# A change to a kernel

A Trainium2 kernel in Tile for eight cores. Each change is traced through the code before it is run; then its result is given, and at the end why.

## The inputs

From the reference program:

~~~python
D_MODEL = 1024
BATCH = 1
SEQ = 512
DEPTH = 2
DN_HEADS = 8
DN_HEAD_DIM = 128
DN_WIDTH = DN_HEADS * DN_HEAD_DIM
DN_CONV = 4
DN_CHUNK = 64
DA_HEADS = 12
DA_HEAD_DIM = 64
DA_WIDTH = DA_HEADS * DA_HEAD_DIM
DA_PATTERNS = ((128, 1), (512, 4), (2048, 16))
DA_BLOCK = 128
ALIBI_MAX_EXP = 8.0
D_FF = 2816
MACARON_WEIGHT = 0.5
NORM_EPS = 1e-6
N_ADA = 9
IN_SPLITS = (3 * DN_WIDTH, DN_WIDTH, DN_HEADS, DN_HEADS,
             DA_WIDTH, DA_WIDTH, DA_WIDTH, D_MODEL, D_MODEL)
IN_COLS = 3 * DN_WIDTH + DN_WIDTH + 2 * DN_HEADS + 3 * DA_WIDTH + 2 * D_MODEL
kernel_name = "hybrid_deltanet_dilated_attn_macaron_adaln"
_drawn_inputs = setup_float32
def setup_float32(seed: int = 0) -> dict:
    key = jax.random.key(0)
    ks = jax.random.split(key, 24)
    f32 = jnp.float32
    D = D_MODEL
    def nrm(k, shape, scale):
        return jax.random.normal(k, shape, f32) * scale
    x = nrm(ks[0], (BATCH, SEQ, D), 1.0)
    c = nrm(ks[1], (BATCH, D), 1.0)
    ada_w = nrm(ks[2], (DEPTH, D, N_ADA * D), 0.5 * D ** -0.5)
    ada_b = nrm(ks[3], (DEPTH, N_ADA * D), 0.02)
    ln_ffn1 = 1.0 + nrm(ks[4], (DEPTH, D), 0.02)
    ln_mix = 1.0 + nrm(ks[5], (DEPTH, D), 0.02)
    ln_ffn2 = 1.0 + nrm(ks[6], (DEPTH, D), 0.02)
    ffn1_wg = nrm(ks[7], (DEPTH, D, D_FF), D ** -0.5)
    ffn1_wu = nrm(ks[8], (DEPTH, D, D_FF), D ** -0.5)
    ffn1_wd = nrm(ks[9], (DEPTH, D_FF, D), D_FF ** -0.5)
    w_in = nrm(ks[10], (DEPTH, D, IN_COLS), D ** -0.5)
    conv_w = nrm(ks[11], (DEPTH, DN_CONV, 3 * DN_WIDTH), DN_CONV ** -0.5)
    a_log = jnp.log(jax.random.uniform(ks[12], (DEPTH, DN_HEADS), f32, 1.0, 16.0))
    dt = jnp.exp(jax.random.uniform(ks[13], (DEPTH, DN_HEADS), f32,
                                    math.log(1e-3), math.log(1e-1)))
    dt_bias = dt + jnp.log(-jnp.expm1(-dt))
    dn_norm = 1.0 + nrm(ks[14], (DEPTH, DN_HEAD_DIM), 0.02)
    w_a = nrm(ks[15], (DEPTH, DN_WIDTH, D), DN_WIDTH ** -0.5)
    w_b = nrm(ks[16], (DEPTH, DA_WIDTH, D), DA_WIDTH ** -0.5)
    w_o = nrm(ks[17], (DEPTH, D, D), D ** -0.5)
    ffn2_wg = nrm(ks[18], (DEPTH, D, D_FF), D ** -0.5)
    ffn2_wu = nrm(ks[19], (DEPTH, D, D_FF), D ** -0.5)
    ffn2_wd = nrm(ks[20], (DEPTH, D_FF, D), D_FF ** -0.5)
    final_norm = 1.0 + nrm(ks[21], (D,), 0.02)
    return {"x": x, "c": c, "ada_w": ada_w, "ada_b": ada_b,
            "ln_ffn1": ln_ffn1, "ln_mix": ln_mix, "ln_ffn2": ln_ffn2,
            "ffn1_wg": ffn1_wg, "ffn1_wu": ffn1_wu, "ffn1_wd": ffn1_wd,
            "w_in": w_in, "conv_w": conv_w, "a_log": a_log, "dt_bias": dt_bias,
            "dn_norm": dn_norm, "w_a": w_a, "w_b": w_b, "w_o": w_o,
            "ffn2_wg": ffn2_wg, "ffn2_wu": ffn2_wu, "ffn2_wd": ffn2_wd,
            "final_norm": final_norm}
def setup_float32(seed=0):
    import zlib
    import numpy as np
    out = dict(_drawn_inputs(seed))
    spreads = {}
    factors = {'ln_ffn1': 8.0, 'ln_mix': 8.0, 'ln_ffn2': 8.0, 'dn_norm': 8.0, 'final_norm': 2.75}
    for name, (base, spread) in spreads.items():
        noise = np.random.default_rng([zlib.crc32(name.encode()), seed]).standard_normal(out[name].shape)
        drawn = base * np.exp(spread * noise) if base else spread * noise
        out[name] = __import__('jax').numpy.asarray(drawn.astype(out[name].dtype))
    for name, factor in factors.items():
        out[name] = (out[name] * factor).astype(out[name].dtype)
    return out
def setup_inputs():
    return {k: jnp.asarray(v).astype(jnp.bfloat16) for k, v in setup_float32(0).items()}
~~~

## The kernel

This version passes the check below. Parts that the changes do not touch are left out, as marked.

~~~python
import ml_dtypes
import random
import numpy as np
from concourse import mybir, bass
BF = mybir.dt.bfloat16
F32 = mybir.dt.float32
HF = mybir.dt.float16
I32 = mybir.dt.int32
AF = mybir.ActivationFunctionType
ALU = mybir.AluOpType
AX = mybir.AxisListType
GROUPS = [list(range(8))]
CORES = ("core_a", "core_b", "hbm")
DEPTH = 2
SEARCH = 400
T = 256
NH = 2
TO = 32
EPS = 1e-6
RSQRT_MAGIC = 0x5F3759DF
L1_A, L1_B, L1_C = 0.11463525851192408, -3.5626643057106246, 8.61387020717565
RS_K, RS_B, RS_C = 4.997312533629441, -3.3343944204772953, 0.3755279533567447
LEVELS = (2, 4, 8, 16, 32, 64)
FT = ((0, 128), (128, 128), (256, 96))
def input_shard_spec():
    return {
        "ada_w": (None, None, CORES),
        "ffn1_wg": (None, None, CORES),
        "ffn1_wu": (None, None, CORES),
        "ffn1_wd": (None, CORES, None),
        "ffn2_wg": (None, None, CORES),
        "ffn2_wu": (None, None, CORES),
        "ffn2_wd": (None, CORES, None),
        "a_log": (None, CORES),
        "dt_bias": (None, CORES),
    }
def _const_f16():
    i = np.arange(128)[:, None]
    j = np.arange(128)[None, :]
    def lower(s):
        return (i // (2 * s) == j // (2 * s)) & ((i // s) % 2 == 1) & ((j // s) % 2 == 0)
    parts = [p.astype(np.float32) for p in ((i == j), (i <= j), (i > j))]
    parts.append(-lower(1).astype(np.float32))
    parts.append(-lower(1).T.astype(np.float32))
    for s in LEVELS:
        parts.append(-lower(s).T.astype(np.float32))
    return np.concatenate(parts, axis=1).astype(np.float16)
def _attn_bias():
    slopes = 2.0 ** (-8.0 * np.arange(1, 13) / 12.0)
    q = np.arange(128)[:, None]
    c = np.arange(512)[None, :]
    d = 384 + q - c
    mult = ((d >= 0) & (d <= 128)).astype(int) + ((d >= 0) & (d % 4 == 0)) + ((d >= 0) & (d % 16 == 0))
    lm = np.where(mult > 0, np.log(np.maximum(mult, 1)), -30000.0)
    out = np.zeros((8, 128, 2, 512), np.float32)
    for core in range(8):
        for s, h in enumerate((core, 8 + core // 2)):
            out[core, :, s, :] = (np.where(mult > 0, -slopes[h] * d, 0.0) + lm) * 8.0
    return out
class K:
    pass
TABLES = {AF.Tanh: (0, 1), AF.Silu: (1,), AF.Exp: (0,)}
TICK, TICK_PHASE = 3.4133, 8.7
LAT = {"PE": 0.2, "DVE": 0.13, "ACT": 0.16, "Pool": 0.15, "W": 2.0, "X": 0.37, "OUT": 0.0}
class Op:
    __slots__ = ("eng", "fn", "cost", "table", "preds", "succs", "prio", "start", "end", "est", "left", "xfer", "idx", "lead", "deg", "cols", "key")
def _span(ap):
    pat = ap.ap
    ps, pn = pat[0]
    off = ap.offset
    p0, c0 = (off // ps, off % ps) if ps else (0, off)
    c1 = c0 + sum((n - 1) * st for st, n in pat[1:]) + 1
    return (p0, p0 + pn, c0, c1)
class Program:
    def __init__(self):
        self.ops = []
        self.writes, self.reads, self.touch = {}, {}, {}
        self.pred = {}
        self.psum = set()
        self.avail = {}
        self.wops = []
        self.lead = 0.0
    def record(self, eng, fn, cost, outs, ins, table=None, xfer=0.0):
        o = Op()
        o.eng, o.fn, o.cost, o.table, o.xfer = eng, fn, cost, table, xfer
        o.preds, o.succs, o.prio, o.idx = {}, [], 0.0, len(self.ops)
        o.est, o.lead, o.cols = 0.0, self.lead, 0
        o.key = outs[0].tensor.name if outs else ""
        self.ops.append(o)
        def dep(j, raw):
            if j != o.idx:
                p = self.ops[j]
                lat = 0.0 if (p.eng == eng and (eng == "PE" or not raw)) else LAT[p.eng]
                if not raw:
                    lat = min(lat, 0.15)
                o.preds[j] = max(o.preds.get(j, 0.0), lat)
        def hit(x, y):
            return x[0] < y[1] and y[0] < x[1] and x[2] < y[3] and y[2] < x[3]
        for a in list(outs) + list(ins):
            n = a.tensor.name
            if n not in self.touch:
                self.touch[n] = []
                pr = self.pred.get(n)
                if pr is not None and eng != "W":
                    for j in self.touch.get(pr, ()):
                        dep(j, False)
        for a in ins:
            n, sp = a.tensor.name, _span(a)
            o.est = max(o.est, self.avail.get(n, 0.0))
            for j, q in self.writes.get(n, ()):
                if n in self.psum or hit(sp, q):
                    dep(j, True)
            if n in self.psum:
                for j, q in self.reads.get(n, ()):
                    if self.ops[j].eng != eng:
                        dep(j, True)
        for a in outs:
            n, sp = a.tensor.name, _span(a)
            for j, q in self.reads.get(n, ()):
                if n in self.psum or hit(sp, q):
                    dep(j, False)
            for j, q in self.writes.get(n, ()):
                if hit(sp, q) or (eng == "PE" and n in self.psum):
                    dep(j, False)
            if eng == "X":
                self.writes[n] = []
                self.reads[n] = []
        for a in ins:
            self.reads.setdefault(a.tensor.name, []).append((o.idx, _span(a)))
            self.touch[a.tensor.name].append(o.idx)
        for a in outs:
            self.writes.setdefault(a.tensor.name, []).append((o.idx, _span(a)))
            self.touch[a.tensor.name].append(o.idx)
        if eng == "W":
            self.wops.append((o, outs[0].tensor.name))
        return o
    def schedule(self):
        ops = self.ops
        for o, n in self.wops:
            pr = self.pred.get(n)
            if pr is not None:
                for j in self.touch.get(pr, ()):
                    if ops[j].eng != "W":
                        o.preds[j] = max(o.preds.get(j, 0.0), 0.2)
        for a, b in zip(self.wops, self.wops[1:]):
            b[0].preds.setdefault(a[0].idx, 0.0)
# ... lines 147 to 160 left out
        for j in reversed(order):
            o = ops[j]
            own = o.cost + (0.4 + o.xfer if o.eng == "X" else 0.0)
            o.prio = own + max([ops[k].prio + lat for k, lat in o.succs], default=0.0)
        best = None
        for lead in (0.0, 4.0, 6.0, 8.0, 10.0, 12.0, 16.0):
            pri = [o.prio + lead * o.lead for o in ops]
            for _ in range(6):
                m, st, en = self.simulate(pri)
                if best is None or m < best[0]:
                    best = (m, pri, st)
                pri = self.backward(en)
        rng = random.Random(7)
        groups = {}
        gid = [groups.setdefault(o.key, len(groups)) for o in ops]
        m, pri, st = best
        off = [0.0] * len(groups)
        for _ in range(SEARCH):
# ... lines 179 to 191 left out
    def backward(self, key):
        ops = self.ops
        left = [len(o.succs) for o in ops]
        est, tail, clk, ready = [0.0] * len(ops), [0.0] * len(ops), {}, {}
        for o in ops:
            if not o.succs:
                ready.setdefault(o.eng, []).append(o.idx)
        for _ in range(len(ops)):
            s0, eng = 1e9, None
            for e, lst in ready.items():
                if lst:
                    t = max(clk.get(e, 0.0), min([est[i] for i in lst]))
                    if t < s0:
                        s0, eng = t, e
            lst = ready[eng]
            i = max([i for i in lst if est[i] <= s0 + 0.02], key=lambda i: key[i])
            lst.remove(i)
            o, t = ops[i], max(s0, est[i])
            x = o.eng == "X"
            clk[eng] = t + (o.xfer if x else o.cost)
            tail[i] = t + o.cost + (0.3 + o.xfer if x else 0.0)
            for j, lat in o.preds.items():
                est[j] = max(est[j], tail[i] + lat)
                left[j] -= 1
                if left[j] == 0:
                    ready.setdefault(ops[j].eng, []).append(j)
        return tail
    def simulate(self, pri):
# ... lines 220 to 223 left out
        end = [0.0] * len(ops)
        clk = {}
        xclk = 0.0
        table = None
        cols = {}
        ready = {}
        for o in ops:
            if o.deg == 0:
                ready.setdefault(o.eng, []).append(o.idx)
        for _ in range(len(ops)):
            s0, e = 1e9, None
            for g, lst in ready.items():
                if lst:
                    t = max(clk.get(g, 0.0), min([est[i] for i in lst]))
                    if t < s0:
                        s0, e = t, g
# ... lines 240 to 243 left out
            elif e == "ACT":
                i = max(cand, key=lambda i: pri[i] - (4.0 if ops[i].table and table not in ops[i].table else 0.0))
            elif e == "W":
                i = min(cand)
# ... lines 248 to 250 left out
            o = ops[i]
            st = max(s0, est[i])
            cost = o.cost
            if o.table and table not in o.table:
                table = o.table[0]
                cost += 1.28
            if e == "PE":
                k = int((st + TICK_PHASE) / TICK)
                if cols.get(k - 1, 0) < 3060:
                    rate = 0.000833
                elif cols.get(k - 2, 0) < 3060:
                    rate = 0.000417
                else:
                    rate = 0.000513
                cost = max(0.025, o.cols * rate)
                cols[k] = cols.get(k, 0) + o.cols
            start[i] = st
            if e == "X":
                clk[e] = st + cost
                xclk = max(st + cost + 0.3, xclk) + o.xfer
                end[i] = xclk
            else:
                clk[e] = end[i] = st + cost
            for k, lat in o.succs:
                est[k] = max(est[k], end[i] + lat)
                left[k] -= 1
                if left[k] == 0:
                    ready.setdefault(ops[k].eng, []).append(k)
        return max(end), start, end
    def issue(self, on_table):
        table = None
        for o in self.schedule():
            if o.table and table not in o.table:
                table = o.table[0]
                on_table(table)
            if o.fn is not None:
                o.fn()
class Eng:
    def __init__(self, raw, name, prog):
        self._raw, self._name, self._prog = raw, name, prog
    def __getattr__(self, op):
        fn = getattr(self._raw, op)
        name, prog = self._name, self._prog
        def call(*args, **kw):
# ... lines 295 to 298 left out
            elif aps:
                outs.append(aps.pop(0))
            if kw.get("accum_out") is not None:
                outs.append(kw["accum_out"])
            ins = aps + [v for k, v in kw.items() if k not in ("out", "accum_out") and hasattr(v, "free_size")]
            n = outs[0].free_size()
            table = None
            if name == "PE":
                cost = max(0.025, n * 0.00042)
            elif name == "DVE":
                slow = any(a.dtype not in (HF, BF) or a.tensor.name in prog.psum for a in ins[:2] + outs[:1])
                per = 1.05 if slow else (0.26 if op in ("tensor_scalar", "tensor_copy") else 0.52)
                cost = 0.065 + n * per / 1000.0
            elif name == "ACT":
                cost = 0.05 + n * 0.84 / 1000.0 + (0.18 if len(outs) > 1 else 0.0)
                f = [a for a in args if not hasattr(a, "free_size") and a in TABLES]
                table = TABLES[f[0]] if f else None
            else:
                cost = 0.1 + n * 2.0 / 1000.0
            o = prog.record(name, lambda: fn(*args, **kw), cost, outs, ins, table)
            if name == "PE":
                o.cols = n
        return call
class Pool:
    def __init__(self, raw, bufs, prog, psum=False):
        self.raw, self.bufs, self.prog, self.psum, self.hist = raw, bufs, prog, psum, {}
    def tile(self, shape, dt, name, tag=None):
        t = self.raw.tile(shape, dt, name=name, tag=tag or name)
        nm = t[:].tensor.name
        if self.psum:
            self.prog.psum.add(nm)
        lst = self.hist.setdefault(tag or name, [])
        if len(lst) >= self.bufs:
            self.prog.pred[nm] = lst[-self.bufs]
        lst.append(nm)
        return t
def kernel(tc, ins, outs):
# ... lines 336 to 353 left out
    ):
        cp, wp, sp, s1 = Pool(cp_raw, 1, prog), Pool(wp_raw, 1, prog), Pool(sp_raw, 2, prog), Pool(s1_raw, 1, prog)
        pm0, pm1 = Pool(pm0_raw, 2, prog, True), Pool(pm1_raw, 2, prog, True)
        po0, po1, pa0, pa1 = [Pool(p, 1, prog, True) for p in (po0_raw, po1_raw, pa0_raw, pa1_raw)]
        V, S, PE, G = Eng(nc.vector, "DVE", prog), Eng(nc.scalar, "ACT", prog), Eng(nc.tensor, "PE", prog), Eng(nc.gpsimd, "Pool", prog)
        SY, SR = nc.sync, nc.scalar
        pools = {"m0": pm0, "m1": pm1, "o0": po0, "o1": po1, "a0": pa0, "a1": pa1}
        def bank(key, dt=F32):
            return pools[key].tile([128, 512 if dt == F32 else 1024], dt, name=key + {F32: "f", BF: "b", HF: "h"}[dt], tag=key)
        idt = cp.tile([128, 128], HF, name="idt")
        cst = cp.tile([128, 10 * 128], HF, name="cst")
        csm = cp.tile([8, 128], BF, name="csm")
        sm = cp.tile([48, 128], BF, name="smalls")
        sm2 = cp.tile([34, 128], BF, name="smalls2")
        ada_rows = [cp.tile([72, 128], BF, name=f"adab{l}") for l in range(DEPTH)]
        ahd = cp.tile([1, 4], BF, name="ahd")
        xin = wp.tile([TO, NH, 1024], BF, name="xin", tag="wd2")
        abias = cp.tile([128, 2, 512], F32, name="abias")
        chain = []
        def wload(out, in_, eff=1.0):
            d = SY.dma_start(out=out, in_=in_)
            depth = 6 if len(chain) < 18 else 3
            if len(chain) >= depth:
                tc.add_manual_dep(d.ins, chain[-depth].ins.name, mybir.DependencyInfo(mybir.DependencyClass.Sync, mybir.DependencyReason.DATA), reason="throttle")
            chain.append(d)
            prog.record("W", None, out.nbytes() / 360e3 / eff * 1.1, [out], [])
# ... lines 380 to 382 left out
        def load_ada(l):
            t = wp.tile([128, 8, 1152], BF, name="ada", tag="ada")
            for k in range(8):
                wload(t[:, k, :], ins["ada_w"][l][k * 128 : (k + 1) * 128, :])
            ada_t[l] = t
# ... lines 388 to 392 left out
        fin_row, dn_row, cv_row = 48, 56, 58
        def load_ln():
            for i, nm in enumerate(("ln_ffn1", "ln_mix", "ln_ffn2")):
                SY.dma_start(out=sm[16 * i : 16 * i + 16, :], in_=ins[nm][:, :].rearrange("l (a p) -> (l a) p", p=128))
        def load_small():
            SY.dma_start(out=sm2[0:8, :], in_=ins["final_norm"][:].rearrange("(a p) -> a p", p=128))
            SY.dma_start(out=sm2[8:10, :], in_=ins["dn_norm"][:, :])
            SY.dma_start(out=sm2[10:34, :], in_=ins["conv_w"][:, :, :].rearrange("l j (f c) -> (l j f) c", f=3)[:, bass.ds(pid * 128, 128)])
            SY.dma_start(out=ada_rows[1][:], in_=ins["ada_b"][1].rearrange("(g p) -> g p", p=128))
            SY.dma_start(out=ahd[0:1, 0:2], in_=ins["a_log"][:, :].rearrange("l o -> o l"))
            SY.dma_start(out=ahd[0:1, 2:4], in_=ins["dt_bias"][:, :].rearrange("l o -> o l"))
            SY.dma_start(out=cst[:], in_=cst_dram[:, 128:1408])
        W = {}
        def load_ffn(l, n):
            wg = wp.tile([128, 8, 352], BF, name=f"wg{l}{n}", tag=f"wg{n}")
            wu = wp.tile([128, 8, 352], BF, name=f"wu{l}{n}", tag=f"wu{n}")
            wd = wp.tile([128, 3, 1024], BF, name=f"wd{l}{n}", tag=f"wd{n}")
# ... lines 410 to 418 left out
        def load_mix(l, mid=None):
            win = wp.tile([128, 8, 1024], BF, name=f"win{l}", tag="win")
            wv = wp.tile([128, 8, 130], BF, name=f"wv{l}", tag="wv")
            src = ins["w_in"][l]
            def cols(dst, off, n):
                s = src[:, bass.ds(off, n)].rearrange("(k p) c -> p k c", p=128)
                if n > 64:
                    wload(dst[:, 0:4, :], s[:, 0:4, :], 0.5)
                    wload(dst[:, 4:8, :], s[:, 4:8, :], 0.5)
                else:
                    wload(dst, s, 0.5)
# ... lines 430 to 433 left out
            cols(wv[:, :, 129:130], pid + 4104, 1)
            if mid is not None:
                mid()
            cols(win[:, :, 384:512], pid * 128 + 3072, 128)
# ... lines 438 to 445 left out
        def load_out(l):
            wa = wp.tile([128, 8, 1024], BF, name=f"wa{l}", tag="wa")
            wb = wp.tile([128, 8, 1024], BF, name=f"wb{l}", tag="wb")
            wo = wp.tile([128, 8, 1024], BF, name=f"wo{l}", tag="ada")
# ... lines 450 to 472 left out
        identb = cp.tile([128, 128], BF, name="identb")
        V.tensor_copy(identb[:], ident)
        ones16 = cp.tile([128, 128], HF, name="ones16")
        V.memset(ones16[:], 1.0)
        ones = cp.tile([128, 128], BF, name="ones")
        V.memset(ones[:], 1.0)
        epst = cp.tile([128, 2, TO], BF, name="epst")
# ... lines 480 to 483 left out
        one1 = cp.tile([128, 2], F32, name="one1")
        V.memset(one1[:, 0:1], 1.0)
        V.memset(one1[:, 1:2], EPS)
        def lvl_mask(k):
            return cst[:, 256 + 128 * k : 384 + 128 * k]
        hT = [cp.tile([128, 8, TO], F32, name=f"h{h}") for h in range(NH)]
        smt = cp.tile([128, 272], F32, name="smt")
        ahc = cp.tile([128, 4], F32, name="ahc")
        cact = cp.tile([128, 8], HF, name="cact")
        col = lambda j: smt[:, j : j + 1]
        convd = [cp.tile([128, 12, 128], BF, name=f"convd{l}") for l in range(DEPTH)]
        dnh = [cp.tile([128, 1], F32, name=f"dnh{l}") for l in range(DEPTH)]
        def startup():
            pc = bank("m0", BF)
            PE.transpose(pc[:, 0:8], csm[:], identb[0:8, 0:8])
            S.activation(cact[:], pc[:, 0:8], AF.Silu)
            for h in range(NH):
                px = bank("m1", BF)
                for m in range(8):
                    PE.transpose(px[:, m * TO : (m + 1) * TO], xin[:, h, m * 128 : (m + 1) * 128], identb[0:TO, 0:TO])
                V.tensor_copy(hT[h][:].rearrange("p a b -> p (a b)"), px[:, 0 : 8 * TO])
            ptr = bank("m0", BF)
            PE.transpose(ptr[:, 128:200], ada_rows[0][:], identb[0:72, 0:72])
            PE.transpose(ptr[:, 0:48], sm[:], identb[0:48, 0:48])
            V.tensor_copy(smt[:, 128:200], ptr[:, 128:200])
            V.tensor_scalar(smt[:, 0:48], ptr[:, 0:48], 32.0 * RS_C, None, op0=ALU.mult)
        def late_consts():
            yield 3.0
            ptr = bank("a0", BF)
            PE.transpose(ptr[:, 0:34], sm2[:], identb[0:34, 0:34])
            PE.transpose(ptr[:, 72:144], ada_rows[1][:], identb[0:72, 0:72])
            V.tensor_scalar(smt[:, 48:56], ptr[:, 0:8], 32.0 * RS_C, None, op0=ALU.mult)
            V.tensor_copy(smt[:, 56:82], ptr[:, 8:34])
            V.tensor_copy(smt[:, 200:272], ptr[:, 72:144])
            pah = bank("a0")
            PE.matmul(pah[:, 0:4], ones[0:1, :], ahd[:], start=True, stop=True)
            V.tensor_copy(ahc[:], pah[:, 0:4])
            S.activation(ahc[:, 0:2], ahc[:, 0:2], AF.Exp)
            V.tensor_scalar(ahc[:, 0:2], ahc[:, 0:2], -1.0, None, op0=ALU.mult)
            for l in range(DEPTH):
                for j in range(4):
                    for f in range(3):
                        G.tensor_scalar(convd[l][:, f * 4 + j, :], identb[:], col(cv_row + (l * 4 + j) * 3 + f), None, op0=ALU.mult)
                    yield 0.5
                V.tensor_scalar(dnh[l][:], col(dn_row + l), 0.5 * RS_C, None, op0=ALU.mult)
        def exchange(stream, dst, src, **kw):
            def run():
                with tc.collective(replica_groups=GROUPS, shared_outs=[dst], sems=1, stream=stream) as cc:
                    inc = cc.remote_dma_broadcast_einops(dst, src, remote_sem=cc.sems[0], **kw)
                    cc.wait_inc(cc.sems[0], inc, acquire=[dst])
            prog.record("X", run, 0.25, [dst], [src], None, dst.nbytes() / 360e3)
        mods = {}
        def modulation(l):
            ada = ada_t[l]
            yield [ada]
            pm = bank("o1")
            for m in range(9):
                for k in range(8):
                    PE.matmul(pm[:, m : m + 1], ada[:, k, m * 128 : (m + 1) * 128], cact[:, k : k + 1], start=(k == 0), stop=(k == 7))
            snd = cp.tile([128, 9], F32, name=f"modsnd{l}")
            V.tensor_copy(snd[:], pm[:, 0:9])
            rcv = cp.tile([128, 8, 9], F32, name=f"modrcv{l}")
            exchange("mod", rcv[:], snd[:], repeat="R p f -> S p R f")
            yield [rcv]
            allm = cp.tile([128, 72], F32, name=f"modall{l}")
            V.tensor_tensor(allm[:], rcv[:].rearrange("p a b -> p (a b)"), smt[:, 128 + 72 * l : 200 + 72 * l], op=ALU.add)
            mod = K()
            mod.a, mod.sh, mod.g = [], [], []
            ag = cp.tile([128, 48], F32, name=f"modag{l}")
            shh = cp.tile([128, 24], HF, name=f"modsh{l}")
            for i, (nm, gs) in enumerate((("ln_ffn1", 16.0), ("ln_mix", 0.5), ("ln_ffn2", 16.0))):
                b = 24 * i
                r = lnrow[nm, l]
                V.scalar_tensor_tensor(ag[:, 8 * i : 8 * i + 8], allm[:, b + 8 : b + 16], 1.0, smt[:, r : r + 8], op0=ALU.add, op1=ALU.mult)
                V.tensor_scalar(ag[:, 24 + 8 * i : 32 + 8 * i], allm[:, b + 16 : b + 24], gs, None, op0=ALU.mult)
                V.tensor_copy(shh[:, 8 * i : 8 * i + 8], allm[:, b : b + 8])
                mod.a.append(ag[:, 8 * i : 8 * i + 8])
                mod.g.append(ag[:, 24 + 8 * i : 32 + 8 * i])
                mod.sh.append(shh[:, 8 * i : 8 * i + 8])
            mods[l] = mod
        def bc8(x):
            return x.unsqueeze(2).to_broadcast([128, 8, TO])
        def rsqrt(x, n, tag):
            y = s1.tile([128, n], F32, name="rs_y", tag="rsy" + tag)
            a = s1.tile([128, n], F32, name="rs_a", tag="rsa" + tag)
            V.tensor_scalar(y[:].bitcast(I32), x.bitcast(I32), -0.5, float(RSQRT_MAGIC), op0=ALU.mult, op1=ALU.add)
            V.tensor_tensor(a[:], y[:], y[:], op=ALU.mult)
            V.tensor_tensor(a[:], a[:], x, op=ALU.mult)
            V.scalar_tensor_tensor(a[:], a[:], RS_B, a[:], op0=ALU.add, op1=ALU.mult)
            V.scalar_tensor_tensor(y[:], a[:], RS_K, y[:], op0=ALU.add, op1=ALU.mult)
            return y
        ybuf = [cp.tile([128, 8, 8, TO], HF, name=f"ybuf{h}") for h in range(NH)]
        pbuf = ybuf
        oabuf = [cp.tile([128, 8, TO], HF, name=f"oabuf{h}") for h in range(NH)]
        obbuf = [cp.tile([128, 8, TO], HF, name=f"obbuf{h}") for h in range(NH)]
        gbuf = [cp.tile([128, 8, 2, TO], HF, name=f"gbuf{h}") for h in range(NH)]
        def yk(h, k):
            return ybuf[h][:, k, :, :].rearrange("p r t -> p (r t)")
        def normed(h, a, sh, y):
            sq = s1.tile([128, 8, TO], BF, name="sq", tag=f"sq{h}")
            S.activation(sq[:], hT[h][:], AF.Square)
            ha = s1.tile([128, 8, TO], F32, name="ha", tag=f"rtmp{h}")
# ... lines 586 to 588 left out
            for q in range(2):
                PE.matmul(ps[:, 0:TO], ones[:], epst[:, q, :], start=(q == 0), stop=False)
            for m in range(8):
                PE.matmul(ps[:, 0:TO], ones[:], sq[:, m, :], start=False, stop=(m == 7))
            yield [ps]
            r = rsqrt(ps[:, 0:TO], TO, f"n{h}")
            rb = r[:].unsqueeze(1).to_broadcast([128, 8, TO])
            if sh is None:
                V.tensor_tensor(y, ha[:], rb, op=ALU.mult)
            else:
                yt = s1.tile([128, 8, TO], HF, name="yt", tag=f"sq{h}")
                V.tensor_tensor(yt[:], ha[:], rb, op=ALU.mult)
                V.tensor_tensor(y, yt[:], bc8(sh), op=ALU.add)
        def norm(h, mod, kind):
            y = s1.tile([128, 8, TO], HF, name="ysnd", tag=f"ysnd{h}")
            yield from normed(h, mod.a[kind], mod.sh[kind], y[:])
            exchange(f"s{h}", ybuf[h][:], y[:], repeat="R p m t -> S p m R t")
            yield [ybuf[h]]
        def residual(h, psrc, g):
            tmp = s1.tile([128, 8, TO], F32, name="rtmp", tag=f"rtmp{h}")
            V.tensor_tensor(tmp[:], psrc.rearrange("p (m t) -> p m t", m=8), bc8(g), op=ALU.mult)
            V.tensor_tensor(hT[h][:], hT[h][:], tmp[:], op=ALU.add)
        def ffn(h, l, n, mod, kind):
            wg, wu, wd = W["ffn", l, n]
            yield from norm(h, mod, kind)
            act = s1.tile([128, 3, T], HF, name="act", tag=f"qkv{h}")
            yield [wg]
            for j, (c0, mt) in enumerate(FT):
                pg, pu = [bank(f"{b}{h}") for b in (("m", "m"), ("a", "o"), ("m", "m"))[j]]
                for k in range(8):
                    PE.matmul(pg[:mt, 0:T], wg[:, k, c0 : c0 + mt], yk(h, k), start=(k == 0), stop=(k == 7))
                t = s1.tile([128, T], F32, name="sil_t", tag=(f"tv{h}", f"zg{h}")[j % 2])
                S.activation(t[:mt], pg[:mt, 0:T], AF.Silu)
                yield [wu]
                for k in range(8):
                    PE.matmul(pu[:mt, 0:T], wu[:, k, c0 : c0 + mt], yk(h, k), start=(k == 0), stop=(k == 7))
                V.scalar_tensor_tensor(act[:mt, j, :], t[:mt], 1.0 / 32.0, pu[:mt, 0:T], op0=ALU.mult, op1=ALU.mult)
                yield None
            part = s1.tile([128, 8, 8, TO], HF, name="part", tag=f"P4{h}")
            yield [act, wd]
            for m in range(0, 8, 2):
                pd = bank(f"m{h}")
                for mm in range(2):
                    for j, (c0, kt) in enumerate(FT):
                        PE.matmul(pd[:, mm * T : (mm + 1) * T], wd[:kt, j, (m + mm) * 128 : (m + mm + 1) * 128], act[:kt, j, :], start=(j == 0), stop=(j == 2))
                for mm in range(2):
                    dst = part[:, :, m + mm, :]
                    srcv = pd[:, mm * T : (mm + 1) * T].rearrange("p (s t) -> p s t", s=8)
                    gc = mod.g[kind][:, m + mm : m + mm + 1]
                    if m in (2, 6):
                        S.activation(dst, srcv, AF.Copy, scale=gc)
                    else:
                        V.tensor_scalar(dst, srcv, gc, None, op0=ALU.mult)
                yield None
            yield [part]
            exchange(f"s{h}", pbuf[h][:], part[:], rearrange="R p S m t -> S p R m t")
            yield [pbuf[h]]
            pr = bank(f"m{h}")
            for r in range(8):
                PE.matmul(pr[:, 0:T], ident, pbuf[h][:, r, :, :].rearrange("p m t -> p (m t)"), start=(r == 0), stop=(r == 7))
            yield [pr]
            V.tensor_tensor(hT[h][:], hT[h][:], pr[:, 0:T].rearrange("p (m t) -> p m t", m=8), op=ALU.add)
        qz = [cp.tile([128, 2, T], HF, name=f"qz{h}") for h in range(NH)]
        for h in range(NH):
            G.memset(qz[h][64:128, 0, :], 0.0)
            G.memset(qz[h][0:64, 1, :], 0.0)
        mixc = {}
        for l in range(DEPTH):
            c = K()
            c.dg, c.dnh = convd[l], dnh[l]
            c.S = cp.tile([128, 128], F32, name=f"state{l}")
            c.Sb = None
            c.kT, c.vt, c.xin = [None, None], [None, None], [None, None]
            c.scan_done = [False, False]
            c.ybg, c.gates = [None, None], [None, None]
            mixc[l] = c
        def proj(pdst, win, h, m):
            for k in range(8):
                PE.matmul(pdst, win[:, k, m * 128 : (m + 1) * 128], yk(h, k), start=(k == 0), stop=(k == 7))
        def out_mm(pdst, w, rcv):
            for m in range(8):
                for r in range(8):
                    PE.matmul(pdst[:, m * TO : (m + 1) * TO], w[:, r, m * 128 : (m + 1) * 128], rcv[:, r, :], start=(r == 0), stop=(r == 7))
                if m % 2 == 1:
                    yield None
        def attention(h, l):
            win, wv, wa, wb, wo = W["mix", l]
            c = mixc[l]
            A = f"a{h}"
# ... lines 678 to 682 left out
            kT = cp.tile([128, T], HF, name="kT", tag=f"kT{h}")
# ... lines 684 to 687 left out
            for t in range(2):
                for k in range(8):
                    PE.matmul(pv[:, t * 128 : (t + 1) * 128], ybuf[h][:, k, 4 * t : 4 * t + 4, :].rearrange("p r t -> p (r t)"), wv[:, k, 0:128], start=(k == 0), stop=(k == 7))
            vt = cp.tile([128, 2, 128], HF, name="vt", tag=f"vt{h}")
            S.copy(vt[:].rearrange("p a b -> p (a b)"), pv[:, 0:256])
# ... lines 693 to 699 left out
            gsnd = s1.tile([128, 8, 2, TO], HF, name="gsnd", tag=f"pT{h}")
            S.activation(gsnd[:].rearrange("p s a t -> p a s t"), pga[:].rearrange("p (a s t) -> p a s t", a=2, s=8), AF.Tanh, scale=0.5)
            yield [gsnd]
            exchange(f"g{h}", gbuf[h][:], gsnd[:], rearrange="R p S a t -> S p R a t")
            if h == 1:
                while c.vt[0] is None:
                    yield 1.0
            ob = s1.tile([128, T], HF, name="ob", tag=f"ob{h}")
            for s in range(2):
                rows = slice(64 * s, 64 * s + 64)
                pT = s1.tile([128, 4, T], HF, name="pT", tag=f"pT{h}")
                for t in range(2):
# ... lines 712 to 718 left out
                    sc = s1.tile([128, 512], F32, name="sc", tag=f"sc{h}")
                    mx = s1.tile([128, 2], F32, name="mx", tag=f"mx{h}")
                    V.tensor_tensor_reduce(out=sc[:, :n], in0=pS_[:, :n], in1=abias[:, s, 384 - 128 * qi : 512], scale=0.125, scalar=-1e30, op0=ALU.add, op1=ALU.max, accum_out=mx[:, 0:1])
                    V.tensor_scalar(mx[:, 1:2], mx[:, 0:1], -1.0, None, op0=ALU.mult)
                    yield [mx]
                    p = s1.tile([128, 512], HF, name="p", tag=f"p{h}")
                    ls = s1.tile([128, 1], F32, name="ls", tag=f"ls{h}")
# ... lines 726 to 748 left out
            ybg = s1.tile([128, 8, TO], F32, name="ybg", tag=f"ybg{h}")
            V.scalar_tensor_tensor(ybg[:], gbuf[h][:, :, 1, :], 1.0, pyb[:, 0:T].rearrange("p (m t) -> p m t", m=8), op0=ALU.add, op1=ALU.mult)
            c.ybg[h] = ybg
        b2 = lambda m: m.unsqueeze(1).to_broadcast([128, 2, 128])
        def mixer(h, l, mod):
            win, wv, wa, wb, wo = W["mix", l]
            c = mixc[l]
            MB, OB = f"m{h}", f"o{h}"
            yield from norm(h, mod, 1)
            run(attention(h, l))
            yield [win]
            xq = cp.tile([128, 3, 3 + T], HF, name="xq", tag=f"xq{h}")
            if h == 0:
                V.memset(xq[:, :, 0:3], 0.0)
            else:
                while c.xin[0] is None:
                    yield 0.5
                V.tensor_copy(xq[:, :, 0:3], c.xin[0][:, :, T : T + 3])
# ... lines 767 to 774 left out
            for t in range(2):
                for k in range(8):
                    PE.matmul(pba[:, t * 2 : t * 2 + 2], ybuf[h][:, k, 4 * t : 4 * t + 4, :].rearrange("p r t -> p (r t)"), wv[:, k, 128:130], start=(k == 0), stop=(k == 7))
            ba = s1.tile([128, 2, 2], F32, name="ba", tag=f"ba{h}")
            V.tensor_copy(ba[:], pba[:, 0:4].rearrange("p (t c) -> p t c", t=2))
# ... lines 780 to 783 left out
            qkv = s1.tile([128, 3, T], HF, name="qkv", tag=f"qkv{h}")
            pc = bank(MB)
            for f in range(2):
                for j in range(4):
                    PE.matmul(pc[:, f * T : (f + 1) * T], c.dg[:, f * 4 + j, :], xq[:, f, j : j + T], start=(j == 0), stop=(j == 3))
            tt_ = s1.tile([128, 2, T], F32, name="ctanh", tag=f"c2{h}")
            S.activation(tt_[:].rearrange("p a b -> p (a b)"), pc[:], AF.Tanh, scale=0.5)
            V.scalar_tensor_tensor(qkv[:, 0:2, :].rearrange("p a b -> p (a b)"), tt_[:].rearrange("p a b -> p (a b)"), 1.0, pc[:], op0=ALU.add, op1=ALU.mult)
            pc2 = bank(OB)
            for j in range(4):
                PE.matmul(pc2[:, 0:T], c.dg[:, 8 + j, :], xq[:, 2, j : j + T], start=(j == 0), stop=(j == 3))
            tv = s1.tile([128, T], F32, name="tv", tag=f"tv{h}")
            S.activation(tv[:], pc2[:, 0:T], AF.Tanh, scale=0.5)
            V.scalar_tensor_tensor(qkv[:, 2, :], tv[:], 1.0, pc2[:, 0:T], op0=ALU.add, op1=ALU.mult)
            beta = s1.tile([128, 2], F32, name="beta", tag=f"beta{h}")
            S.activation(beta[:], ba[:, :, 0], AF.Tanh, scale=0.5)
            sq = s1.tile([128, 2, T], BF, name="sqqk", tag=f"E{h}")
            S.activation(sq[:].rearrange("p a b -> p (a b)"), qkv[:, 0:2, :].rearrange("p a b -> p (a b)"), AF.Square)
            V.tensor_scalar(beta[:], beta[:], 0.5, 0.5, op0=ALU.mult, op1=ALU.add)
            hb = s1.tile([128, 2], F32, name="hb", tag=f"hb{h}")
            V.tensor_scalar(hb[:], beta[:], 0.5, None, op0=ALU.mult)
            ga = s1.tile([128, 2], F32, name="ga", tag=f"ga{h}")
            V.tensor_scalar(ga[:], ba[:, :, 1], ahc[:, 2 + l : 3 + l], None, op0=ALU.add)
            na = s1.tile([128, 2], F32, name="na", tag=f"na{h}")
# ... lines 808 to 813 left out
            s4 = s1.tile([128, 4], F32, name="s4", tag=f"s4{h}")
            V.tensor_scalar(s4[:], pss[:, 0:4], 0.25, EPS, op0=ALU.mult, op1=ALU.add)
            r4 = rsqrt(s4[:], 4, f"q{h}")
            rqk = s1.tile([128, 2, 2, 128], HF, name="rqk", tag=f"rqk{h}")
# ... lines 818 to 823 left out
            l0 = s1.tile([128, 2], F32, name="l0", tag=f"l0{h}")
            le = s1.tile([128, 2], F32, name="le", tag=f"le{h}")
            V.scalar_tensor_tensor(l0[:], na[:], L1_B, na[:], op0=ALU.add, op1=ALU.mult)
            V.scalar_tensor_tensor(l0[:], l0[:], L1_C, na[:], op0=ALU.add, op1=ALU.mult)
            S.activation(le[:], l0[:], AF.Exp, scale=-L1_A)
            V.scalar_tensor_tensor(le[:], na[:], 1.0, le[:], op0=ALU.add, op1=ALU.mult)
            V.scalar_tensor_tensor(le[:], l0[:], L1_A, le[:], op0=ALU.mult, op1=ALU.add)
            V.scalar_tensor_tensor(ga[:], ga[:], 0.0, le[:], op0=ALU.max, op1=ALU.add)
            V.tensor_scalar(ga[:], ga[:], -1.0, ahc[:, l : l + 1], op0=ALU.add, op1=ALU.mult)
            gh = s1.tile([128, 2, 2], HF, name="gh", tag=f"gh{h}")
            gl = s1.tile([128, 2], F32, name="gl", tag=f"gl{h}")
# ... lines 835 to 838 left out
            gU = s1.tile([128, 2, 2, 128], HF, name="gU", tag=f"gU{h}")
# ... lines 840 to 855 left out
            E = s1.tile([128, 2, 2, 128], HF, name="E", tag=f"E{h}")
            S.activation(E[:].rearrange("p a b c -> p (a b c)"), pD[:], AF.Exp)
            eg = s1.tile([128, 262], F32, name="eg", tag=f"eg{h}")
            S.activation(eg[:], pe2[:, 0:262], AF.Exp)
            qkn = s1.tile([128, 2, T], HF, name="qkn", tag=f"qkn{h}")
# ... lines 861 to 866 left out
            Em = s1.tile([128, 2, 2, 128], HF, name="Em", tag=f"Em{h}")
# ... lines 868 to 877 left out
            M = s1.tile([128, 2, 128], HF, name="M", tag=f"M{h}")
# ... lines 879 to 886 left out
            TT = sp.tile([128, 2, 2, 128], HF, name="TT", tag=f"TT{h}")
            V.tensor_tensor(TT[:, :, 0, :], M[:], b2(lvl_mask(0)), op=ALU.mult)
            N = s1.tile([128, 2, 128], HF, name="N", tag=f"N{h}")
            S.copy(N[:].rearrange("p t c -> p (t c)"), pN[:, 0:256])
            bg = s1.tile([128, 2], F32, name="bg", tag=f"bg{h}")
            V.tensor_tensor(bg[:], beta[:], eg[:, 256:258], op=ALU.mult)
            AT = s1.tile([128, 2, 128], HF, name="AT", tag=f"AT{h}")
# ... lines 894 to 897 left out
            Ns = s1.tile([128, 6, 2, 128], HF, name="Ns", tag=f"P4{h}")
# ... lines 899 to 901 left out
            kbg = s1.tile([128, 2, 128], HF, name="kbg", tag=f"kbg{h}")
            kd = s1.tile([128, 2, 128], HF, name="kd", tag=f"kd{h}")
            vb = s1.tile([128, 2, 128], HF, name="vb", tag=f"vb{h}")
# ... lines 905 to 909 left out
            for i in range(6):
                pX = [bank(MB) for _ in range(2)]
                X = sp.tile([128, 2, 128], HF, name="X", tag=f"X{h}")
# ... lines 913 to 916 left out
                if i == 0:
                    qg = s1.tile([128, T], HF, name="qg", tag=f"qg{h}")
                    V.tensor_tensor(qg[:], qkn[:, 0, :], eg[:, 0:T], op=ALU.mult)
                pY = [bank(MB) for _ in range(2)]
                Tn = sp.tile([128, 2, 2, 128], HF, name="TT", tag=f"TT{h}")
# ... lines 922 to 926 left out
                PE.matmul(pY[1][:, 128:256], ident, TT[:, 1, 1, :], start=True, stop=False)
                PE.matmul(pY[1][:, 128:256], X[:, 1, :], TT[:, 1, 1, :], start=False, stop=True)
                S.copy(Tn[:, 1, :, :].rearrange("p b c -> p (b c)"), pY[1][:, 0:256])
                TT = Tn
                if i == 2:
                    pz = bank(OB)
                    proj(pz[:, 0:T], win, h, 3)
                    zg = s1.tile([128, T], F32, name="zg", tag=f"zg{h}")
                    tz = s1.tile([128, T], F32, name="tz", tag=f"tv{h}")
                    S.activation(tz[:], pz[:, 0:T], AF.Tanh, scale=0.5)
                    V.scalar_tensor_tensor(zg[:], tz[:], 1.0, pz[:, 0:T], op0=ALU.add, op1=ALU.mult)
                yield [TT]
# ... lines 939 to 942 left out
            wT = s1.tile([128, 2, 128], HF, name="wT", tag=f"N{h}")
            S.mul(wT[:].rearrange("p a b -> p (a b)"), pW[:, 0:256], -1.0)
            if h == 1:
                while not c.scan_done[0]:
                    yield 0.5
            po = bank(OB)
            for t in range(2):
                yield [wT] + ([c.Sb] if c.Sb is not None else [])
                first = c.Sb is None
                pU = bank(MB)
                PE.matmul(pU[:, 0:128], TT[:, t, 1, :], vb[:, t, :], start=True, stop=first)
                if not first:
                    PE.matmul(pU[:, 0:128], wT[:, t, :], c.Sb[:], start=False, stop=True)
                yield [pU]
                vn = s1.tile([128, 128], HF, name="vn", tag=f"vn{h}")
                V.tensor_copy(vn[:], pU[:, 0:128])
                yield [vn]
                last = h == NH - 1 and t == 1
                if not last:
                    pS = bank(MB)
                    PE.matmul(pS[:, 0:128], kd[:, t, :], vn[:], start=True, stop=True)
                osl = po[:, t * 128 : (t + 1) * 128]
                if not first:
                    PE.matmul(osl, c.Sb[:], qg[:, t * 128 : (t + 1) * 128], start=True, stop=False)
                PE.matmul(osl, vn[:], AT[:, t, :], start=first, stop=True)
                if not last:
                    yield [pS]
                    Sb = sp.tile([128, 128], HF, name="Sb", tag="Sb")
                    if first:
                        V.tensor_copy(Sb[:], pS[:, 0:128])
                        V.tensor_copy(c.S[:], pS[:, 0:128])
                    else:
                        V.scalar_tensor_tensor(Sb[:], c.S[:], eg[:, 260 + t : 261 + t], pS[:, 0:128], op0=ALU.mult, op1=ALU.add)
                        if not (h == NH - 1):
                            V.scalar_tensor_tensor(c.S[:], c.S[:], eg[:, 260 + t : 261 + t], pS[:, 0:128], op0=ALU.mult, op1=ALU.add)
                    c.Sb = Sb
            c.scan_done[h] = True
            yield [po]
            so = s1.tile([128, T], BF, name="so", tag=f"rqk{h}")
            S.activation(so[:], po[:, 0:T], AF.Square)
            ogz = s1.tile([128, T], F32, name="ogz", tag=f"gU{h}")
            V.scalar_tensor_tensor(ogz[:], po[:, 0:T], c.dnh[:], zg[:], op0=ALU.mult, op1=ALU.mult)
            yield [so]
            pos = bank(MB)
# ... lines 987 to 989 left out
            s2 = s1.tile([128, 2], F32, name="s2", tag=f"s2{h}")
            V.tensor_scalar(s2[:], pos[:, 0:2], 1.0 / 128.0, EPS, op0=ALU.mult, op1=ALU.add)
            r2 = rsqrt(s2[:], 2, f"o{h}")
            dgo = s1.tile([128, 2, 128], HF, name="diag", tag=f"M{h}")
            for i in range(2):
                V.tensor_scalar(dgo[:, i, :], ident, r2[:, i : i + 1], None, op0=ALU.mult)
            yield [dgo]
            pob = bank(MB)
            PE.matmul(pob[:, 0:T], ones16[:], dgo[:].rearrange("p a b -> p (a b)"), start=True, stop=True)
            yield [pob]
            oa = s1.tile([128, 8, TO], HF, name="oa", tag=f"oa{h}")
            V.tensor_tensor(oa[:].rearrange("p a b -> p (a b)"), ogz[:], pob[:, 0:T], op=ALU.mult)
            exchange(f"s{h}", oabuf[h][:], oa[:], rearrange="R p S t -> S p R t")
            yield [oabuf[h], wa]
            pya = bank(MB)
            yield from out_mm(pya, wa, oabuf[h])
            yield [pya]
            mgt = s1.tile([128, 8, TO], F32, name="mgt", tag=f"rtmp{h}")
            V.scalar_tensor_tensor(mgt[:], gbuf[h][:, :, 0, :], 1.0, pya[:, 0:T].rearrange("p (m t) -> p m t", m=8), op0=ALU.add, op1=ALU.mult)
            while c.ybg[h] is None:
                yield 0.5
            yield [c.ybg[h]]
            mg = s1.tile([128, 8, TO], HF, name="mgb", tag=f"mgb{h}")
            V.tensor_tensor(mg[:], mgt[:], c.ybg[h][:], op=ALU.add)
            yield [mg, wo]
            pho = bank(MB)
            yield from out_mm(pho, wo, mg)
            yield [pho]
            residual(h, pho[:, 0:T], mod.g[1])
        def final(h):
            y = s1.tile([128, 8, TO], HF, name="yfin", tag=f"ysnd{h}")
# ... lines 1021 to 1026 left out
            fo = s1.tile([TO, 1024], BF, name="fo", tag=f"P4{h}")
            V.tensor_copy(fo[:, 0:512], pf[0:TO, 0:512])
            S.copy(fo[:, 512:1024], pf[0:TO, 512:1024])
            yield [fo]
            fr = wp.tile([TO, 8, 1024], BF, name=f"fr{h}", tag=("win", "wa")[h])
            exchange(f"s{h}", fr[:], fo[:], repeat="R p c -> S p R c")
            prog.record("OUT", lambda: SY.dma_start(out=outs[0][0, h * T : (h + 1) * T, :].rearrange("(r p) c -> p r c", p=TO), in_=fr[:]), 0.1, [], [fr[:]])
        def run(g, h=None):
            if h is not None:
                prog.lead = 1.0 - h
            for _ in g:
                pass
        for x, t in ((csm, 3.5), (idt, 4.0), (xin, 6.0), (sm, 11.0), (sm2, 19.0), (ada_rows[0], 8.0), (ada_rows[1], 19.0), (ahd, 19.0), (cst, 20.0)):
            prog.avail[x[:].tensor.name] = t
        startup()
        run(late_consts())
        run(modulation(0))
        for l in range(DEPTH):
            for h in range(NH):
                run(ffn(h, l, 1, mods[l], 0), h)
            if l == 0:
                run(modulation(1))
            for h in range(NH):
                run(mixer(h, l, mods[l]), h)
            for h in range(NH):
                run(ffn(h, l, 2, mods[l], 2), h)
        for h in range(NH):
            run(final(h), h)
        def on_table(t):
            SR.preload_act_table_set({0: "exp_and_others", 1: "silu_and_others"}[t])
# ... lines 1057 to 1059 left out
~~~

## The check

Each version is built for the chip and then run in the instruction-level simulator with its race detector on. The run must end, and the outputs must be finite and agree with the reference within bounds. A version can fail by a data race, a semaphore race, a deadlock, NaN or inf, wrong values, a read of memory that it has not written, or a refusal by the build. The simulator fills memory that was never written with NaN and refuses most reads of bytes that still belong to an earlier tile. Tile gives a tile its slot at its first write; tiles of one tag take their slots in the order in which the code first writes them, while other ready work may be reordered; a deadlock over slots is found when the kernel is built. The race detector takes semaphore waits and drains, with what follows from them, as order. Queue order serves between TensorE's matmuls and transposes, except in the row-tile case below; on another engine it does not order a compute instruction's write after an earlier compute instruction's read, whatever the distance. It also counts as data races, when nothing orders them, two engines on one PSUM bank and 32-partition quadrant, reads included; two matmuls from different row tiles of one tiling mode into one bank and quadrant; and two Pool instructions in which different Q7 cores both read or both write the same 16 partitions, the cores being counted from each operand's start partition. A wait on an engine's compute instruction covers its earlier compute instructions. Most reads of SBUF or PSUM bytes last written under another tensor's name are refused, padding included.

## Change 1, to the kernel above

~~~diff
--- before.py
+++ after.py
@@ -98,12 +98,13 @@
             return x[0] < y[1] and y[0] < x[1] and x[2] < y[3] and y[2] < x[3]
         for a in list(outs) + list(ins):
             n = a.tensor.name
-            if n not in self.touch:
+            first = n not in self.touch
+            if first:
                 self.touch[n] = []
-                pr = self.pred.get(n)
-                if pr is not None and eng != "W":
-                    for j in self.touch.get(pr, ()):
-                        dep(j, False)
+            pr = self.pred.get(n)
+            if pr is not None and eng != "W" and (first or n not in self.psum):
+                for j in self.touch.get(pr, ()):
+                    dep(j, False)
         for a in ins:
             n, sp = a.tensor.name, _span(a)
             o.est = max(o.est, self.avail.get(n, 0.0))
@@ -266,11 +267,13 @@
                 cols[k] = cols.get(k, 0) + o.cols
             start[i] = st
             if e == "X":
-                clk[e] = st + cost
+                clk[e] = clk["Pool"] = st + cost
                 xclk = max(st + cost + 0.3, xclk) + o.xfer
                 end[i] = xclk
             else:
                 clk[e] = end[i] = st + cost
+                if e == "Pool":
+                    clk["X"] = st + cost
             for k, lat in o.succs:
                 est[k] = max(est[k], end[i] + lat)
                 left[k] -= 1
@@ -491,7 +494,7 @@
         ahc = cp.tile([128, 4], F32, name="ahc")
         cact = cp.tile([128, 8], HF, name="cact")
         col = lambda j: smt[:, j : j + 1]
-        convd = [cp.tile([128, 12, 128], BF, name=f"convd{l}") for l in range(DEPTH)]
+        convd = {}
         dnh = [cp.tile([128, 1], F32, name=f"dnh{l}") for l in range(DEPTH)]
         def startup():
             pc = bank("m0", BF)
@@ -521,10 +524,6 @@
             S.activation(ahc[:, 0:2], ahc[:, 0:2], AF.Exp)
             V.tensor_scalar(ahc[:, 0:2], ahc[:, 0:2], -1.0, None, op0=ALU.mult)
             for l in range(DEPTH):
-                for j in range(4):
-                    for f in range(3):
-                        G.tensor_scalar(convd[l][:, f * 4 + j, :], identb[:], col(cv_row + (l * 4 + j) * 3 + f), None, op0=ALU.mult)
-                    yield 0.5
                 V.tensor_scalar(dnh[l][:], col(dn_row + l), 0.5 * RS_C, None, op0=ALU.mult)
         def exchange(stream, dst, src, **kw):
             def run():
@@ -573,7 +572,7 @@
             V.scalar_tensor_tensor(y[:], a[:], RS_K, y[:], op0=ALU.add, op1=ALU.mult)
             return y
         ybuf = [cp.tile([128, 8, 8, TO], HF, name=f"ybuf{h}") for h in range(NH)]
-        pbuf = ybuf
+        pbuf = [None, None]
         oabuf = [cp.tile([128, 8, TO], HF, name=f"oabuf{h}") for h in range(NH)]
         obbuf = [cp.tile([128, 8, TO], HF, name=f"obbuf{h}") for h in range(NH)]
         gbuf = [cp.tile([128, 8, 2, TO], HF, name=f"gbuf{h}") for h in range(NH)]
@@ -641,6 +640,7 @@
                         V.tensor_scalar(dst, srcv, gc, None, op0=ALU.mult)
                 yield None
             yield [part]
+            pbuf[h] = s1.tile([128, 8, 8, TO], HF, name="pbuf", tag=f"c2{h}")
             exchange(f"s{h}", pbuf[h][:], part[:], rearrange="R p S m t -> S p R m t")
             yield [pbuf[h]]
             pr = bank(f"m{h}")
@@ -655,7 +655,7 @@
         mixc = {}
         for l in range(DEPTH):
             c = K()
-            c.dg, c.dnh = convd[l], dnh[l]
+            c.dnh = dnh[l]
             c.S = cp.tile([128, 128], F32, name=f"state{l}")
             c.Sb = None
             c.kT, c.vt, c.xin = [None, None], [None, None], [None, None]
@@ -753,6 +753,7 @@
         def mixer(h, l, mod):
             win, wv, wa, wb, wo = W["mix", l]
             c = mixc[l]
+            c.dg = convd[l]
             MB, OB = f"m{h}", f"o{h}"
             yield from norm(h, mod, 1)
             run(attention(h, l))
@@ -997,7 +998,7 @@
             pob = bank(MB)
             PE.matmul(pob[:, 0:T], ones16[:], dgo[:].rearrange("p a b -> p (a b)"), start=True, stop=True)
             yield [pob]
-            oa = s1.tile([128, 8, TO], HF, name="oa", tag=f"oa{h}")
+            oa = s1.tile([128, 8, TO], HF, name="oa", tag=f"qg{h}")
             V.tensor_tensor(oa[:].rearrange("p a b -> p (a b)"), ogz[:], pob[:, 0:T], op=ALU.mult)
             exchange(f"s{h}", oabuf[h][:], oa[:], rearrange="R p S t -> S p R t")
             yield [oabuf[h], wa]
@@ -1009,7 +1010,7 @@
             while c.ybg[h] is None:
                 yield 0.5
             yield [c.ybg[h]]
-            mg = s1.tile([128, 8, TO], HF, name="mgb", tag=f"mgb{h}")
+            mg = s1.tile([128, 8, TO], HF, name="mgb", tag=f"ysnd{h}")
             V.tensor_tensor(mg[:], mgt[:], c.ybg[h][:], op=ALU.add)
             yield [mg, wo]
             pho = bank(MB)
@@ -1031,6 +1032,11 @@
             fr = wp.tile([TO, 8, 1024], BF, name=f"fr{h}", tag=("win", "wa")[h])
             exchange(f"s{h}", fr[:], fo[:], repeat="R p c -> S p R c")
             prog.record("OUT", lambda: SY.dma_start(out=outs[0][0, h * T : (h + 1) * T, :].rearrange("(r p) c -> p r c", p=TO), in_=fr[:]), 0.1, [], [fr[:]])
+        def conv_diag(l):
+            convd[l] = cp.tile([128, 12, 128], BF, name=f"convd{l}", tag="convd")
+            for f in range(3):
+                for j in range(4):
+                    S.activation(convd[l][:, f * 4 + j, :], identb[:], AF.Copy, scale=col(cv_row + (l * 4 + j) * 3 + f))
         def run(g, h=None):
             if h is not None:
                 prog.lead = 1.0 - h
@@ -1046,6 +1052,7 @@
                 run(ffn(h, l, 1, mods[l], 0), h)
             if l == 0:
                 run(modulation(1))
+            conv_diag(l)
             for h in range(NH):
                 run(mixer(h, l, mods[l]), h)
             for h in range(NH):
~~~

### Trace

1. Hunks in order.
 - `record`: the tag-predecessor dependency now applies to every SBUF touch of a tile, not only the first. PSUM tiles keep first-touch only.
 - `simulate`: "X" and "Pool" share one clock. Cost model only.
 - `convd = {}`: two constant tiles disappear.
 - `late_consts`: 24 Pool `tensor_scalar` ops are removed; `dnh` stays.
 - `pbuf = [None, None]`: `pbuf` is no longer an alias of `ybuf`.
 - `ffn`: `pbuf[h]` is a new `s1` tile, tag `c2{h}`, shared with `ctanh`.
 - `mixc` and `mixer`: `c.dg` is set inside `mixer`.
 - `oa`: tag `oa{h}` becomes `qg{h}`.
 - `mgb`: tag `mgb{h}` becomes `ysnd{h}`.
 - `conv_diag`: 12 ScalarE copies per layer into a one-buffer tag `convd`, called before the mixers of each layer.

2. `record`: can the extra edges close a cycle? `dep(j, False)` adds edges only to indices recorded earlier, and `j != o.idx` excludes the op itself. The only edges to later ops come from `schedule`, where a "W" load of n waits on `self.touch.get(pr, ())` with `ops[j].eng != "W"`. Take a matmul reading the second layer's `wg`. It already depends on that tile's load, and the load already waits for the non-W touches of the first layer's `wg`. The new edges repeat that path, plus edges to the older loads, which the older matmuls follow. For tiles not loaded by W, all new edges point backward and run from an op on n to the users of its predecessor. No cycle follows from the printed lines; parts of `schedule` are left out.

3. Does the rule cover a tile with many writers? Layer 1's `convd` has 12 ACT writes with disjoint spans. Under the first-touch rule only write 0 would depend on layer 0's readers, and write 5 could be scheduled ahead of them. With `(first or n not in self.psum)` all 12 get edges to the 12 layer-0 writes and to every recorded `c.dg` matmul. Both layer-0 mixers are recorded before `conv_diag(1)`, so the reader list is complete.

4. `simulate`: X sets `clk["Pool"]`, Pool sets `clk["X"]`. Every start is at least the shared clock, so neither moves back. Priorities can change and another topological order can win. All cores run the same program with `random.Random(7)`, so the collective order is the same on each core.

5. `conv_diag` operands: `S.activation(convd[l][:, f * 4 + j, :], identb[:], AF.Copy, scale=col(...))`. The input is a [128,128] bf16 SBUF tile, the scale a [128,1] fp32 SBUF column, the output a bf16 SBUF slice. The Trainium skill's ScalarE page allows a per-partition pointer as scale and an fp32 affine; the 2-byte write restriction concerns PSUM only. Index check: f=0, j=0 gives slot 0 and column 58; f=1, j=2 at l=0 gives slot 6 and column 58+2·3+1=65; f=2, j=3 at l=1 gives slot 11 and column 58+7·3+2=81. `V.tensor_copy(smt[:, 56:82], ptr[:, 8:34])` wrote 56 to 81, so column 81 is covered. The formula equals the removed one, and all 12 slots are written.

6. Are dependencies and tables seen? `call` collects keyword values that have `free_size`, so `scale` enters `ins` and the op depends on the `smt` write. `AF.Copy` is not a key of `TABLES`, so no switch is requested; the skill lists copy as filler present in every set. Part of `__getattr__` is left out.

7. Is `convd[l]` present when read? The run loop calls `conv_diag(l)` and then `run(mixer(...))`, where `c.dg = convd[l]` executes. The old read in the `mixc` loop is gone, so the empty dict is not indexed early. Removing the `yield 0.5` lines changes nothing, because `run` drains the generator; `yield 3.0` still makes `late_consts` a generator.

8. `pbuf` in tag `c2{h}`: bytes are 8·8·32·2 = 4096 per partition, against `ctanh` 2·256·4 = 2048. For h=0 the tag order is pbuf (ffn1, l0), ctanh (l0), pbuf (ffn2, l0), pbuf (ffn1, l1), ctanh (l1), pbuf (ffn2, l1). Is any tile still live when the next is first written? `ctanh` is last read by the `scalar_tensor_tensor` writing `qkv[:, 0:2, :]`, recorded long before ffn2. `pbuf` is last read by the eight `ident` matmuls, recorded before the next ffn or mixer. The X op touches the new tile first and so takes edges to all touches of the old one. Each tag h belongs to one half, so h=0 and h=1 do not cross. No slot wait points backward.

9. Could a peer write into this slot while `ctanh` is still being read locally? The destination is passed as `shared_outs=[dst]`, and the waiting side acquires it through `acquire=[dst]`. The local slot is taken only after the `ctanh` accessors, and the collective's ready signal follows that acquisition; peers wait for ready signals. `fr{h}` already puts a broadcast destination in a recycled slot (`win`/`wa`), so this use of `shared_outs` on a pool tile is known to build and run.

10. Could separating `pbuf` from `ybuf` let stream `s{h}` confuse increments? With the alias, being ready for the second exchange implied that the local `ybuf` readers were done. Now core A's `pbuf` may be free while A still waits for a late y from core C, and B may already be finished. Would B's second increment satisfy A's first wait? The same shape is in `mixer`: `ybuf[h]` and then `oabuf[h]` on stream `s{h}`, where `oabuf[h]` has no earlier reader at l=0. That pair runs race-free, so separation within a stream does not rest on equal destinations. The new pair has the same conditions: B's `part` needs B's `ybuf`, as B's `oa` does.

11. Does anything still rely on the alias for contents? The eight-block reduction reads `pbuf[h][:, r, :, :]`, which the exchange just filled: 8 senders times [8, 32] columns covers all 4096 bytes. `ybuf[h]` is refilled by `norm` before each `yk` use. `ctanh` is wholly written by its `activation` before its read, so stale pbuf bytes in the slot are not read under another name.

12. `oa` in `qg{h}`: both hold 512 bytes. `qg` is written at i == 0 and read by the `osl` matmuls; at h=0, t=0 in each layer `first` is true and that half is simply unread. `oa` is written after `ogz`, which reads `po`, so after those matmuls. Layer 1's `qg` takes edges to the layer-0 X op that reads `oa`. The exchange source is tracked as an operand, so its slot is not released early.

13. `mgb` in `ysnd{h}`: 8·32·2 = 512 bytes for both. Order per half: y (ffn1), y (mixer), mg, y (ffn2), and at the end yfin. The mixer's y is read only by its X op, which precedes everything derived from `ybuf`. `mg` is last read inside `out_mm(pho, wo, mg)`, before the residual that the next norm needs. The order is the data order.

14. Space: `c2` grows by 2·2048 = 4096 bytes; `convd` loses 3072; the `oa` and `mgb` tags lose up to 2048. If unseen lines still use those two tags, growth is 1024 bytes; otherwise the sum falls by 1024. The whole total cannot be formed.

15. Weighing: the riskiest new access is the peers' remote write into the `c2{h}` slot after `ctanh`. It closes on `shared_outs=[dst]` with `acquire=[dst]`, and on the pred edges that put the X op after `ctanh`'s reader. The stream question in step 10 is the residual risk, answered by the y-then-oa pair. No printed line leads to a fault; the forecast is that the version passes.

Verdict before the run: it passes the check (chance of passing: 82 in 100).

### Result

The version passed the check.

## Why change 1 passed

A near version deadlocked:

~~~text
concourse.bass_interp.DeadlockException: Deadlock detected!
Tile wo0_210 (needed by I-227, InstDMACopy from kernel.py::376) is waiting for a slot of tag 'ada' of pool 'wts' (bufs=1); all of that tag's slots are held by ada_186.
Tile convd1_819 (needed by I-1423, InstActivation from kernel.py::320) is waiting for a slot of tag 'convd' of pool 'const' (bufs=1); all of that tag's slots are held by convd0_418.
Tile m0f_382 (needed by I-1460, InstMatmult from kernel.py::320) is waiting for a slot of tag 'm0' of pool 'pm0' (bufs=2); all of that tag's slots are held by m0f_378, m0f_379.
[cut]
~~~

From that version to this one:

~~~diff
--- before.py
+++ after.py
@@ -99,10 +99,11 @@
         for a in list(outs) + list(ins):
             n = a.tensor.name
-            if n not in self.touch:
+            first = n not in self.touch
+            if first:
                 self.touch[n] = []
-                pr = self.pred.get(n)
-                if pr is not None and eng != "W":
-                    for j in self.touch.get(pr, ()):
-                        dep(j, False)
+            pr = self.pred.get(n)
+            if pr is not None and eng != "W" and (first or n not in self.psum):
+                for j in self.touch.get(pr, ()):
+                    dep(j, False)
         for a in ins:
             n, sp = a.tensor.name, _span(a)
~~~

The easiest place to break was the one-buffer tag `convd`. Layer 1's `convd1` has twelve separate ACT writes into the slot that `convd0` holds until its last `c.dg` matmul. The writes have disjoint spans, so no write-after-write edge joins them.

In the near version the tag-predecessor edges stood under `if n not in self.touch:`. Only the first recorded write, slot 0, then waited for `convd0`'s users. The other eleven could be sorted ahead of layer 0's matmuls, and `issue` calls `o.fn()` in that sorted order. Tile gives the slot at the first write issued, so a `convd1` write issued ahead of some `convd0` readers waits for a release that those readers must bring.

The message shows this: `convd1_819`, needed by `I-1423, InstActivation`, waits while `convd0_418` holds the slot. The entries for `m0f_382` and `wo0_210` are likely work stuck behind it; the message is cut and does not print the links.

Here `(first or n not in self.psum)` gives every touch of an SBUF tile, "W" loads apart, the edges to its predecessor's recorded touches, so all twelve writes follow all layer-0 readers. Both layer-0 mixers are recorded before `conv_diag(1)`, so the list is complete. The deciding rule comes from the code and the message. The deadlock is found while building, so no program reaches a chip.

The trace in hindsight. The forecast was right. Step 3 decided it: it saw that under first-touch "write 5 could be scheduled ahead of" layer 0's readers and named the condition that stops it. It did not say that this would end as a slot deadlock.

The recounts agree: 4096 against 2048 bytes for `c2`, columns 65 and 81, and growth between -1024 and 1024 bytes.

Steps 2 and 6 touched left-out parts of `schedule` and `__getattr__`, and step 14 could not form the total; the pass settles all three for this build. It also settles, in the simulator, the doubt of step 10 about stream `s{h}` and of step 9 about the recycled `c2` slot. It settles nothing about a chip.

To carry over. When a tile written by several independent instructions moves into a recycled one-buffer tag under a hand-made scheduler, check that every one of its writes, not only the first recorded, is ordered after the last reader of the slot's earlier tile.
